# A change to a kernel

A Trainium2 kernel in Tile. Each change is traced through the code before it is run; then its result is given, and at the end why.

## The inputs

From the reference program:

~~~python
D_MODEL = 2048
BATCH = 1
SEQ = 512
DEPTH = 1
CHUNK = 64
EPS = 1e-6
MIN_FORGET = 1e-30
A_VAL = 128
A_KEY = 128
A_VW = D_MODEL // 2
A_HEADS = A_VW // A_VAL
A_KW = A_HEADS * A_KEY
B_WIDTH = D_MODEL // 2
B_WINDOWS = (2, 4, 8, 16)
B_GROUPS = len(B_WINDOWS)
B_GW = B_WIDTH // B_GROUPS
IN_SIZES = (A_KW, A_KW, A_VW, A_VW, B_WIDTH, B_WIDTH, D_MODEL, D_MODEL)
IN_COLS = sum(IN_SIZES)
IN_SPLITS = [int(v) for v in np.cumsum(IN_SIZES)[:-1]]
kernel_name = "hybrid_hgrn2_pool_gated_trunk"
_drawn_inputs = setup_inputs
def setup_inputs(seed: int = 0) -> dict:
    key = jax.random.key(seed)
    ks = jax.random.split(key, 16)
    nrm = jax.random.normal
    f32 = jnp.float32
    return {
        "x": nrm(ks[0], (BATCH, SEQ, D_MODEL), f32),
        "c": nrm(ks[1], (BATCH, D_MODEL), f32),
        "w_ada": nrm(ks[2], (DEPTH, D_MODEL, 3 * D_MODEL), f32) * (0.5 * D_MODEL ** -0.5),
        "b_ada": nrm(ks[3], (DEPTH, 3 * D_MODEL), f32) * 0.02,
        "norm_pre": 1.0 + 0.1 * nrm(ks[4], (DEPTH, D_MODEL), f32),
        "norm_post": 1.0 + 0.1 * nrm(ks[5], (DEPTH, D_MODEL), f32),
        "w_in": nrm(ks[6], (DEPTH, D_MODEL, IN_COLS), f32) * D_MODEL ** -0.5,
        "lower_bounds": nrm(ks[7], (DEPTH, A_KW), f32),
        "hgrn_norm": 1.0 + 0.1 * nrm(ks[8], (DEPTH, A_VW), f32),
        "pool_w": nrm(ks[9], (DEPTH, B_GROUPS, B_GW, B_GW), f32) * B_GW ** -0.5,
        "pool_scale": 1.0 + 0.1 * nrm(ks[10], (DEPTH, B_WIDTH), f32),
        "w_proj_a": nrm(ks[11], (DEPTH, A_VW, D_MODEL), f32) * A_VW ** -0.5,
        "w_proj_b": nrm(ks[12], (DEPTH, B_WIDTH, D_MODEL), f32) * B_WIDTH ** -0.5,
        "w_out": nrm(ks[13], (DEPTH, D_MODEL, D_MODEL), f32) * D_MODEL ** -0.5,
    }
def setup_inputs(seed=0):
    import zlib
    import numpy as np
    out = dict(_drawn_inputs(seed))
    spreads = {}
    factors = {}
    for name, (base, spread) in spreads.items():
        noise = np.random.default_rng([zlib.crc32(name.encode()), seed]).standard_normal(out[name].shape)
        drawn = base * np.exp(spread * noise) if base else spread * noise
        out[name] = __import__('jax').numpy.asarray(drawn.astype(out[name].dtype))
    for name, factor in factors.items():
        out[name] = (out[name] * factor).astype(out[name].dtype)
    return out
~~~

## The kernel

This version passes the check below. Lines that stand in the diff are not repeated here, as marked.

~~~python
# ... lines 1 to 4 stand in the diff
from concourse.masks import make_identity
from concourse._compat import with_exitstack
F32 = mybir.dt.float32
F32R = mybir.dt.float32r
I32 = mybir.dt.int32
AF = mybir.ActivationFunctionType
ALU = mybir.AluOpType
P = 128
D = 2048
S = 512
KT = D // P
TT = S // P
NH = 8
EPS = 1e-6
# ... lines 19 to 24 stand in the diff
@with_exitstack
def trunk(ctx, tc, x, c, w_ada, b_ada, norm_pre, norm_post, w_in, lower_bounds, hgrn_norm,
          pool_w, pool_scale, w_proj_a, w_proj_b, w_out, out):
    nc = tc.nc
    x, w_ada, w_in, out = x[0], w_ada[0], w_in[0], out[0]
    pool_w, w_proj_a, w_proj_b, w_out = pool_w[0], w_proj_a[0], w_proj_b[0], w_out[0]
    const = ctx.enter_context(tc.tile_pool(name="const", bufs=1))
    act = ctx.enter_context(tc.tile_pool(name="act", bufs=1))
    ring = ctx.enter_context(tc.tile_pool(name="ring", bufs=1))
    small = ctx.enter_context(tc.tile_pool(name="small", bufs=2))
    dram = ctx.enter_context(tc.tile_pool(name="dram", bufs=1, space=bass.MemoryType.DRAM))
    ps = ctx.enter_context(tc.tile_pool(name="ps", bufs=4, space=bass.MemoryType.PSUM))
    pg = ctx.enter_context(tc.tile_pool(name="pg", bufs=4, space=bass.MemoryType.PSUM))
    def t_h(name, dt=F32R):
        return act.tile([P, S], dt, tag="h", bufs=32, name=name)
    def t_s(name, dt=F32):
        return act.tile([P, S], dt, tag="s", bufs=32, name=name)
    def t_w(name, n=S, dt=F32):
        return act.tile([P, 528], dt, tag="w", bufs=10, name=name)[:, :n]
    def t_ps(name):
        return ps.tile([P, S], F32, tag="ps", name=name)
    def t_pg(name):
        return pg.tile([P, S], F32, tag="pg", name=name)
    last_load = [None]
    def load(dst, src):
        if last_load[0] is None:
            d = nc.sync.dma_start(dst, src)
        else:
            with tc.issue_after(last_load[0]):
# ... lines 54 to 61 stand in the diff
    nc.vector.memset(ones, 1.0)
    ones_v = const.tile([P, P], F32R, name="ones_v")
    nc.vector.tensor_scalar(ones_v, ones, 1.0 / P, None, op0=ALU.mult)
    eps_t = const.tile([P, 1], F32, name="eps_t")
    nc.vector.memset(eps_t, EPS)
    scan_mask = const.tile([P, S], F32, name="scan_mask")
    nc.vector.memset(scan_mask, 1.0)
    nc.vector.memset(scan_mask.rearrange("p (c t) -> p c t", t=CH)[:, :, 0:1], 0.0)
# ... lines 70 to 78 stand in the diff
                                pattern=[[-step, nb], [0, m]], channel_multiplier=1)
# ... lines 80 to 89 stand in the diff
        (R_C, R_NP, c), (R_NP, R_SH, norm_pre), (R_SH, R_LB, b_ada[:, 0:2 * D]),
        (R_LB, R_HN, lower_bounds), (R_HN, R_PS, hgrn_norm), (R_PS, NR, pool_scale),
    ):
        nc.scalar.dma_start(vec_in[r0:r1, :], src.rearrange("o (r p) -> (o r) p", p=P))
    def w_piece(name, src, k0, nk, c0, n, eng=None):
        raw = ring.tile([P, nk, n], F32, tag="raw", bufs=4, name=f"{name}_raw")
        load(raw, src[k0 * P:(k0 + nk) * P, c0:c0 + n].rearrange("(k p) n -> p k n", p=P))
# ... lines 97 to 103 stand in the diff
        last_hi[0] = ins_of(nc.scalar.copy(hi, src))
# ... lines 105 to 113 stand in the diff
    nc.vector.tensor_copy(vec, vp[:, :NR])
    c_act = const.tile([P, KT], F32, name="c_act")
    nc.scalar.activation(c_act, vec[:, R_C:R_NP], AF.Silu)
    lb_raw = vec[:, R_LB:R_HN]
    lb = const.tile([P, NH], F32, name="lb")
    oml = const.tile([P, NH], F32, name="oml")
    lb_e = const.tile([P, NH], F32, name="lb_e")
    lb_r = const.tile([P, NH], F32, name="lb_r")
    lb_m = const.tile([P, NH], F32, name="lb_m")
    nc.vector.tensor_copy(lb_m, lb_raw)
    nc.vector.tensor_sub(lb_e, lb_raw, lb_m)
    nc.scalar.activation(lb_e, lb_e, AF.Exp)
    nc.vector.reciprocal(lb_r, lb_e)
    nc.vector.tensor_mul(lb_e, lb_e, lb_r)
    nc.vector.tensor_sub(lb, lb_e, lb_e)
    nc.vector.tensor_scalar(oml, lb, -1.0, 1.0, op0=ALU.mult, op1=ALU.add)
    ada_acc = {}
    def ada_sum(k, k0, n, src):
        if k < 2:
            ada_acc[k0, k] = t_w(f"ada_acc_{k0}_{k}", n)
        acc = ada_acc[k0, k % 2]
        if k < 2:
            nc.vector.tensor_scalar(acc, src, c_act[:, k:k + 1], None, op0=ALU.mult)
        else:
            nc.vector.scalar_tensor_tensor(acc, src, c_act[:, k:k + 1], acc, op0=ALU.mult, op1=ALU.add)
        if k == KT - 1:
            nc.vector.tensor_add(acc, acc, ada_acc[k0, 0])
            ada_acc[k0] = acc
    def ada(k0, nk, rows=range(KT)):
        n = 2 * nk * P
        for k in rows:
            a = (t_h(f"ada_{k0}_{k}", F32) if k0 < 4 else t_s(f"ada_{k0}_{k}"))[:, :n]
            load(a.rearrange("p (s n) -> p s n", s=2),
                 w_ada[k * P:(k + 1) * P, 0:2 * D].rearrange("p (s n) -> p s n", s=2)[:, :, k0 * P:(k0 + nk) * P])
            ada_sum(k, k0, n, a)
    for kr in range(0, KT, 4):
        a0 = ring.tile([P, 4, 2, P], F32, tag="raw", bufs=4, name=f"ada_0_{kr}")
        for i in range(2):
            load(a0[:, :, i], w_ada[kr * P:(kr + 4) * P, i * D:i * D + P].rearrange("(r p) n -> p r n", p=P))
        for r in range(4):
            ada_sum(kr + r, 0, 2 * P, a0[:, r].rearrange("p s n -> p (s n)"))
    xq = [[t_s(f"x_{t}_{j}") for j in range(4)] for t in range(TT)]
    for t in range(TT):
        for j in range(4):
            load(xq[t][j], x[t * P:(t + 1) * P, j * S:(j + 1) * S])
    def rstd_of(ssum, n, tag, r):
        v = small.tile([P, 1], F32, tag=f"{tag}_v", name=f"{tag}_v")
        r0 = small.tile([P, 1], F32, tag=f"{tag}_r", name=f"{tag}_r")
        y = small.tile([P, 1], F32, tag=f"{tag}_y", name=f"{tag}_y")
        nc.vector.tensor_scalar(v, ssum, 1.0 / n, EPS, op0=ALU.mult, op1=ALU.add)
        nc.scalar.activation(r0, v, AF.Sqrt)
        nc.vector.reciprocal(r0, r0)
        nc.vector.scalar_tensor_tensor(y, r0, r0, v, op0=ALU.mult, op1=ALU.mult)
        nc.vector.tensor_scalar(y, y, -0.5, 1.5, op0=ALU.mult, op1=ALU.add)
        nc.vector.tensor_mul(r, r0, y)
    g_base = const.tile([P, KT], F32, name="g_base")
    nc.vector.scalar_tensor_tensor(g_base, vec[:, R_SC:R_LB], 1.0, vec[:, R_NP:R_SH], op0=ALU.add, op1=ALU.mult)
    warm = small.tile([P, 1], F32, tag="warm", name="warm")
    nc.scalar.activation(warm, lb_e[:, 0:1], AF.Sqrt)
    ssx = const.tile([P, TT, 4], F32, name="ssx")
    rx = const.tile([P, TT], F32, name="rx")
    diag = [const.tile([P, P], F32, name=f"diag_{t}") for t in range(TT)]
    with tc.high_priority():
        for t in range(TT):
            for j in range(4):
                junk = t_w(f"junk_{t}_{j}")
                nc.scalar.activation(junk, xq[t][j], AF.Square, accum_out=ssx[:, t, j:j + 1])
            s1 = small.tile([P, 1], F32, tag="s1", name=f"ssx_{t}")
            nc.vector.reduce_sum(s1, ssx[:, t], axis=mybir.AxisListType.X)
            rstd_of(s1, D, "rx", rx[:, t:t + 1])
            rx_done = nc.vector.tensor_scalar(diag[t], ident, rx[:, t:t + 1], None, op0=ALU.mult)
    hh, hl = [None] * KT, [None] * KT
    def make_h(k0, nk):
        acc = ada_acc[k0]
        mp = t_pg(f"mod_ps_{k0}")
        for i in range(2 * nk):
            nc.tensor.matmul(mp[:, i:i + 1], acc[:, i * P:(i + 1) * P], ones[:, 0:1], start=True, stop=True)
        sh = const.tile([P, nk], F32, name=f"sh_{k0}")
        g = const.tile([P, nk], F32, name=f"g_{k0}")
        for r in range(nk):
            k = k0 + r
            nc.scalar.activation(g[:, r:r + 1], mp[:, nk + r:nk + r + 1], AF.Identity,
                                 scale=vec[:, R_NP + k:R_NP + k + 1], bias=g_base[:, k:k + 1])
            nc.scalar.activation(sh[:, r:r + 1], mp[:, r:r + 1], AF.Identity, bias=vec[:, R_SH + k:R_SH + k + 1])
        for r in range(nk):
            k = k0 + r
            tp = t_pg(f"xT_{k}")
            for t in range(TT):
                o, xs = tp[:, t * P:(t + 1) * P], xq[t][k // 4][:, (k % 4) * P:(k % 4 + 1) * P]
                if k < 4:
                    nc.tensor.matmul(o, xs, diag[t], start=True, stop=True)
                else:
                    nc.tensor.transpose(o, xs, ident)
            hf = t_w(f"hf_{k}")
            nc.scalar.activation(hf, tp, AF.Identity, scale=g[:, r:r + 1], bias=sh[:, r:r + 1])
            hh[k], hl[k] = split(f"h_{k}", hf, t_h, nc.gpsimd)
    def cols(name, src, k0, nk, c0, xh, xl, outs, k_first, k_last, eng=None):
        cols_mm(w_piece(name, src, k0, nk, c0, P * len(outs), eng), k0, nk, xh, xl, outs, k_first, k_last)
    def cols_mm(w, k0, nk, xh, xl, outs, k_first, k_last):
        wh, wl = w
        for m, o in enumerate(outs):
            for r in range(nk):
                k = k0 + r
                mm3(o, wh[:, r, m * P:(m + 1) * P], wl[:, r, m * P:(m + 1) * P],
                    xh[k], xl[k], k == k_first, k == k_last)
    def proj2(name, src, nk, c0, xh, xl, outs):
        for k0 in range(0, nk, 4):
            cols(f"{name}_{k0}", src, k0, 4, c0, xh, xl, outs, 0, nk - 1)
    def in2(name, c0):
        outs = [t_ps(f"{name}_ps0"), t_ps(f"{name}_ps1")]
        proj2(name, w_in, KT, c0, hh, hl, outs)
        return outs
    a_raw, q_t, v_t = [None] * NH, [None] * NH, [[None] * TT for _ in range(2)]
    def evac_f(h, p):
        a_raw[h] = t_s(f"a_{h}")
        nc.scalar.copy(a_raw[h], p)
    def evac_q(h, p):
        q_t[h] = t_s(f"q_{h}")
        nc.scalar.activation(q_t[h], p, AF.Silu)
    def v_half(i):
        outs = [t_ps(f"v_{i}_ps{t}") for t in range(TT)]
        for k0 in range(0, KT, 2):
            wh, wl = w_piece(f"v_{i}_{k0}", w_in, k0, 2, OFF_V + i * S, S)
            for r in range(2):
# ... lines 238 to 246 stand in the diff
                nc.scalar.copy(v_t[i][t], outs[t])
            else:
                nc.vector.tensor_copy(v_t[i][t], outs[t])
    y_dram = [dram.tile([NH, P, S], F32, name="ya_dram"), dram.tile([NH, P, S], F32, name="yb_dram")]
    sz_a = [None] * NH
    o_sb = [None] * NH
    def hgrn(h):
        lb_h, oml_h = lb[:, h:h + 1], oml[:, h:h + 1]
        sg = t_w(f"sg_{h}")
        nc.scalar.activation(sg, a_raw[h], AF.Sigmoid)
        kk = t_w(f"k_{h}")
        nc.scalar.activation(kk, a_raw[h], AF.Sigmoid, scale=-1.0)
        nc.vector.tensor_scalar(kk, kk, oml_h, None, op0=ALU.mult)
        nc.vector.tensor_scalar(sg, sg, oml_h, lb_h, op0=ALU.mult, op1=ALU.add)
        nc.vector.tensor_scalar(sg, sg, MIN_FORGET, None, op0=ALU.max)
        l1 = t_w(f"l1_{h}")
        nc.vector.tensor_scalar(l1, sg, 1.0 / LN_SPLIT, None, op0=ALU.min)
        nc.vector.tensor_scalar(sg, sg, 1.0 / LN_SPLIT, None, op0=ALU.max)
        nc.scalar.activation(l1, l1, AF.Ln, scale=LN_SPLIT)
        nc.scalar.activation(sg, sg, AF.Ln)
        nc.vector.tensor_add(l1, l1, sg)
        v2 = lambda t: t.rearrange("p (b two) -> p b two", two=2)
        kp, qp = t_w(f"kp_{h}"), t_w(f"qp_{h}")
        nc.scalar.activation(v2(kp)[:, :, 0], v2(l1)[:, :, 1], AF.Exp, scale=0.5)
        nc.scalar.activation(v2(kp)[:, :, 1], v2(l1)[:, :, 1], AF.Exp, scale=-0.5)
        q = q_t[h]
        nc.vector.tensor_mul(v2(qp)[:, :, 0], v2(q)[:, :, 0], v2(kp)[:, :, 1])
        nc.vector.tensor_mul(v2(qp)[:, :, 1], v2(q)[:, :, 1], v2(kp)[:, :, 0])
        nc.vector.tensor_mul(kp, kk, kp)
        L = sg
# ... lines 277 to 323 stand in the diff
        nc.vector.tensor_sub(R.rearrange("p (c t) -> p c t", t=CH), Lc[:, :, CH - 1:CH].to_broadcast([P, 8, CH]), Lc)
        nc.scalar.activation(R, R, AF.Exp)
        G = small.tile([P, 2, 8], F32, tag="G", name=f"G_{h}")
        nc.gpsimd.memset(G, 0.0)
        T4 = T.rearrange("p (a b) -> p a b", b=4)
        G4 = G[:, 0].rearrange("p (a b) -> p a b", b=4)
        nc.gpsimd.tensor_copy(G4[:, :, 0], T4[:, :, 1])
        nc.gpsimd.tensor_copy(G4[:, :, 3], T4[:, :, 2])
        nc.gpsimd.tensor_copy(G[:, 1, 2:3], T[:, 3:4])
        nc.gpsimd.tensor_add(G[:, 1, 1:2], G[:, 1, 2:3], T[:, 2:3])
        nc.gpsimd.tensor_add(G[:, 1, 0:1], G[:, 1, 1:2], T[:, 1:2])
        nc.gpsimd.tensor_copy(G[:, 1, 5:6], T[:, 4:5])
# ... lines 336 to 390 stand in the diff
        sz_a[h] = sz
    def finish_a(h):
        y = o_sb[h]
        nc.vector.scalar_tensor_tensor(y, y, vec[:, R_HN + h:R_HN + h + 1], sz_a[h], op0=ALU.mult, op1=ALU.mult)
        nc.gpsimd.dma_start(y_dram[0][h], y)
    pooled = [None] * NH
    def pool_tile(i, p):
        w = WINDOWS[i // 2]
        v = t_w(f"vb_{i}", 528)
        nc.vector.memset(v[:, 0:16], 0.0)
        nc.scalar.copy(v[:, 16:528], p)
        cur, n, lo = v, 1, 0
        while n < w:
            nxt = t_w(f"vb_{i}_{n}", 528)
            lo += n
            nc.vector.tensor_add(nxt[:, lo:528], cur[:, lo:528], cur[:, lo - n:528 - n])
            cur, n = nxt, 2 * n
        if w > 1:
            nc.vector.scalar_tensor_tensor(cur[:, 16:16 + w - 1], cur[:, 16:16 + w - 1], float(w),
                                           inv_pos[:, 0:w - 1], op0=ALU.mult, op1=ALU.mult)
        pl = t_w(f"pl_{i}")
        nc.vector.scalar_tensor_tensor(pl, cur[:, 16:528], 1.0 / w, v[:, 16:528], op0=ALU.mult, op1=ALU.subtract)
        pooled[i] = split(f"pl_{i}", pl, t_s)
    def pool_group(gi, zp):
        hi, lo = w_piece(f"pw_{gi}", pool_w[gi], 0, 2, 0, 256)
        for m in range(2):
            i = 2 * gi + m
            sz = t_w(f"szb_{i}")
            nc.scalar.activation(sz, zp[m], AF.Silu)
            mx = t_pg(f"mix_{i}")
            for k in range(2):
                ph, pl = pooled[2 * gi + k]
                mm3(mx, hi[:, k, m * P:(m + 1) * P], lo[:, k, m * P:(m + 1) * P], ph, pl, k == 0, k == 1)
            y = t_w(f"yb_{i}")
            nc.vector.scalar_tensor_tensor(y, mx, vec[:, R_PS + i:R_PS + i + 1], sz, op0=ALU.mult, op1=ALU.mult)
            nc.gpsimd.dma_start(y_dram[1][i], y)
    gate = [None] * 4
    def gate_rows(j, k):
        if k == 0:
            gate[j] = t_w(f"gate_{j}")
        t = t_w(f"gw_{j}_{k}")
        load(t, w_ada[k * P:(k + 1) * P, 2 * D + j * S:2 * D + (j + 1) * S])
        if k == 0:
            nc.vector.tensor_scalar(gate[j], t, c_act[:, 0:1], None, op0=ALU.mult)
        else:
            nc.vector.scalar_tensor_tensor(gate[j], t, c_act[:, k:k + 1], gate[j], op0=ALU.mult, op1=ALU.add)
    def gate_finish(j):
        acc = gate[j]
        br = t_w(f"bg_{j}")
        load(br[0:1, :], b_ada[:, 2 * D + j * S:2 * D + (j + 1) * S])
        nc.vector.tensor_add(acc[0:1, :], acc[0:1, :], br[0:1, :])
# ... lines 442 to 448 stand in the diff
    gp = nc.gpsimd
    def banks(name):
        return [t_ps(f"{name}_{i}") for i in range(4)], [t_pg(f"{name}_{i}") for i in range(4, 6)]
    saved = {"A": [None] * 6, "B": [None] * 6}
    def w_part(name, k0, k1):
        return [w_piece(f"{name}_{k0}_{i}", w_in, k0, k1 + 1 - k0, c0, n * P, gp)
                for i, (c0, n) in enumerate({"A": A, "B": B}[name])]
    def mm_part(name, w, banks_, k0, k1, k_first, k_last):
        for i in range(2):
            cols_mm(w[i], k0, k1 + 1 - k0, hh, hl, banks_[i], k_first, k_last)
    def spill(name, banks_):
        for i, p in enumerate(banks_[0] + banks_[1]):
            if saved[name][i] is None:
                saved[name][i] = t_s(f"saved_{name}_{i}")
                nc.scalar.copy(saved[name][i], p)
            else:
                nc.vector.tensor_add(saved[name][i], p, saved[name][i])
    def x_scale(j):
        for t in range(TT):
            nc.scalar.activation(xq[t][j], xq[t][j], AF.Copy, scale=rx[:, t:t + 1])
    runs = [("A", (0, 0), (1, 2)), ("B", (0, 0), (1, 2), (3, 4)), ("A", (3, 4), (5, 6)), ("B", (5, 6), (7, 8)),
            ("A", (7, 8), (9, 10)), ("B", (9, 10), (11, 12)), ("A", (11, 12), (13, 14), (15, 15)), ("B", (13, 14), (15, 15))]
    chunks = [(r[0], k0, k1, r[1][0], r[-1][1]) for r in runs for k0, k1 in r[1:]]
    H0, H1 = range(KT // 2), range(KT // 2, KT)
    ada_at = {0: [(1, range(KT))], 1: [(3, H0)], 2: [(3, H1)], 3: [(5, H0)], 4: [(5, H1)], 5: [(7, H0)], 6: [(7, H1)],
              7: [(9, H0)], 8: [(9, H1)], 9: [(11, H0)], 10: [(11, H1)], 11: [(13, H0)], 12: [(13, H1)], 13: [(15, range(KT))]}
    h_at = {0: 0, 1: 1, 3: 3, 5: 5, 7: 7, 9: 9, 11: 11, 13: 13, 14: 15}
    scale_at = {2: 1, 5: 2, 9: 3}
    w_next = w_part("A", 0, 0)
    for n, (name, k0, k1, k_first, k_last) in enumerate(chunks):
        w, w_ins = w_next, last_w[0]
        for k, rows in ada_at.get(n, ()):
            with tc.issue_after(ins_of(rx_done)):
                ada(k, 1 if k == 15 else 2, rows)
        if n + 1 < len(chunks):
            w_next = w_part(*chunks[n + 1][:3])
        if n in h_at:
            with tc.issue_after(w_ins) if n > 1 else nullcontext():
                make_h(h_at[n], 1 if h_at[n] in (0, 15) else 2)
        if n in scale_at:
            with tc.issue_after(last_hi[0]):
                x_scale(scale_at[n])
        if k0 == k_first:
            p = banks(f"g0_{n}")
        mm_part(name, w, p, k0, k1, k_first, k_last)
        if k1 == k_last:
            spill(name, p)
    for i in range(4):
        a_raw[i], a_raw[4 + i] = saved["A"][i], saved["B"][i]
    for i in range(2):
# ... lines 499 to 526 stand in the diff
            if (m + 2) % 8 == 0:
                gate_finish((b * KT + m) // 8)
            for r in range(2):
                sig[b][m + r] = t_s(f"sig{b}_{m + r}")
                nc.scalar.activation(sig[b][m + r], o2[r], AF.Sigmoid)
    yh, yl = [[None] * NH, [None] * NH], [[None] * NH, [None] * NH]
    for b in range(2):
        for k in range(NH):
            y = t_w(f"y{b}_{k}")
            nc.gpsimd.dma_start(y, y_dram[b][k])
            yh[b][k], yl[b][k] = split(f"y{b}_{k}", y, t_h)
    mh, ml = [None] * KT, [None] * KT
    for m in range(0, KT, 2):
        pa = [t_ps(f"pa_{m}"), t_ps(f"pa_{m + 1}")]
        proj2(f"pa{m}", w_proj_a, NH, m * P, yh[0], yl[0], pa)
        pb = [t_pg(f"pb_{m}"), t_pg(f"pb_{m + 1}")]
        proj2(f"pb{m}", w_proj_b, NH, m * P, yh[1], yl[1], pb)
        for r in range(2):
            sa, sb = sig[0][m + r], sig[1][m + r]
            nc.vector.tensor_mul(sa, pa[r], sa)
            nc.vector.tensor_mul(sb, pb[r], sb)
            mg = t_w(f"mg_{m + r}")
            nc.vector.tensor_add(mg, sa, sb)
            mh[m + r], ml[m + r] = split(f"m_{m + r}", mg, t_s)
    og = [[None] * 4 for _ in range(TT)]
    xr = [[None] * 4 for _ in range(TT)]
    ss = [const.tile([P, 4], F32, name=f"ss_{t}") for t in range(TT)]
    def out_cols(j, split_k, done):
        alloc = t_ps if j % 2 == 0 else t_pg
# ... lines 556 to 564 stand in the diff
            for t in range(TT):
                for r in range(2):
                    mm(t, k + r, r, w)
        rest = [(k, piece(k)) for k in range(split_k, KT, 2)]
        for t in range(TT):
            for k, w in rest:
                for r in range(2):
                    mm(t, k + r, r, w)
            junk = t_w(f"ojunk_{j}_{t}")
            nc.scalar.activation(junk, outs[t], AF.Square, accum_out=ss[t][:, j:j + 1])
            og[t][j] = t_h(f"og_{t}_{j}", F32)
            nc.vector.tensor_mul(og[t][j], outs[t], gate[j])
            done(t)
    def finish(t):
        s1 = small.tile([P, 1], F32, tag="s1", name=f"s1_{t}")
        nc.vector.reduce_sum(s1, ss[t], axis=mybir.AxisListType.X)
        ro = small.tile([P, 1], F32, tag="ro", name=f"ro_{t}")
        rstd_of(s1, D, "ro", ro)
        for j in range(4):
            if j == 0:
                nc.gpsimd.tensor_scalar(og[t][j], og[t][j], ro, 1.0, op0=ALU.mult, op1=ALU.mult)
                nc.gpsimd.tensor_add(og[t][j], og[t][j], xr[t][j])
            else:
                nc.vector.scalar_tensor_tensor(og[t][j], og[t][j], ro, xr[t][j], op0=ALU.mult, op1=ALU.add)
            nc.sync.dma_start(out[t * P:(t + 1) * P, j * S:(j + 1) * S], og[t][j])
    for j in range(3):
        out_cols(j, KT, lambda t: None)
    for t in range(TT):
        for j in range(4):
            xr[t][j] = t_h(f"xr_{t}_{j}", F32)
            nc.gpsimd.dma_start(xr[t][j], x[t * P:(t + 1) * P, j * S:(j + 1) * S])
    out_cols(3, KT // 2, finish)
_INS = ["x", "c", "w_ada", "b_ada", "norm_pre", "norm_post", "w_in", "lower_bounds", "hgrn_norm",
        "pool_w", "pool_scale", "w_proj_a", "w_proj_b", "w_out"]
_OUTS = [((1, 512, 2048), "float32")]
def kernel(**inputs):
    import numpy as _np
    import concourse.bacc as _bacc
    import concourse.tile as _tile
    from concourse import mybir as _mybir
    from concourse.bass_utils import run_bass_kernel_spmd as _run
    nc = _bacc.Bacc("TRN2", target_bir_lowering=False, num_devices=1)
    arrays, args = {}, []
    for name in _INS:
        a = _np.ascontiguousarray(inputs[name])
        arrays[f"in_{name}_dram"] = a
        args.append(nc.dram_tensor(f"in_{name}_dram", a.shape, _mybir.dt.from_np(a.dtype), kind="ExternalInput").ap())
    for i, (shape, dtype) in enumerate(_OUTS):
        dt = _mybir.dt.from_np(_np.dtype(dtype))
        args.append(nc.dram_tensor(f"out_{i}_dram", shape, dt, kind="ExternalOutput").ap())
    with _tile.TileContext(nc) as tc:
        trunk(tc, *args)
    r = _run(nc, [arrays], core_ids=[0])
    got = tuple(r.results[0][f"out_{i}_dram"] for i in range(len(_OUTS)))
    return got[0]
~~~

## The check

Each version is built for the chip and then run in the instruction-level simulator with its race detector on. The run must end, and the outputs must be finite and agree with the reference within bounds. A version can fail by a data race, a semaphore race, a deadlock, NaN or inf, wrong values, a read of memory that it has not written, or a refusal by the build. The simulator fills memory that was never written with NaN and refuses most reads of bytes that still belong to an earlier tile. Tile gives a tile its slot at its first write; tiles of one tag take their slots in the order in which the code first writes them, while other ready work may be reordered; a deadlock over slots is found when the kernel is built.

## Change 1, to the kernel above

~~~diff
--- before.py
+++ after.py
@@ -1,4 +1,5 @@
 from contextlib import ExitStack, nullcontext
+from itertools import cycle
 import concourse.bass as bass
 import concourse.tile as tile
 from concourse import mybir
@@ -19,6 +20,7 @@
 MIN_FORGET = 1e-30
 CH = 64
 LN_SPLIT = 2.0**50
+D0, D1, D2, D3, D4, D5, D6 = 20, 10, 12, 10, 6, 5, 6
 WINDOWS = (2, 4, 8, 16)
 OFF_Q, OFF_F, OFF_V, OFF_ZA = 0, 1024, 2048, 3072
 OFF_VB, OFF_ZB, OFF_GA, OFF_GB = 4096, 5120, 6144, 8192
@@ -54,8 +56,33 @@
                 d = nc.sync.dma_start(dst, src)
         last_load[0] = ins_of(d)
     last_hi, last_w = [None], [None]
+    turn = cycle((0, 1))
     def ins_of(d):
         return getattr(d, "ins", d)
+    in_order, last_mm = [False], [None]
+    def matmul(o, lhsT, rhs, start, stop):
+        if in_order[0] and last_mm[0] is not None:
+            with tc.issue_after(last_mm[0]):
+                d = nc.tensor.matmul(o, lhsT, rhs, start=start, stop=stop)
+        else:
+            d = nc.tensor.matmul(o, lhsT, rhs, start=start, stop=stop)
+        last_mm[0] = ins_of(d)
+    def transpose(o, src):
+        with tc.issue_after(last_mm[0]):
+            last_mm[0] = ins_of(nc.tensor.transpose(o, src, ident))
+    steps, wait, heads_done = [], [0], []
+    def tick(n=1):
+        wait[0] -= n
+        while steps and wait[0] <= 0:
+            try:
+                wait[0] += next(steps[0])
+            except StopIteration:
+                steps.pop(0)
+        if not steps:
+            wait[0] = 0
+    def finish_heads(n):
+        while steps and len(heads_done) < n:
+            tick(1)
     ident = const.tile([P, P], F32, name="ident")
     make_identity(nc, ident)
     ones = const.tile([P, P], F32, name="ones")
@@ -70,9 +97,8 @@
     inv_pos = const.tile([P, 16], F32, name="inv_pos")
     for i in range(16):
         nc.gpsimd.memset(inv_pos[:, i:i + 1], 1.0 / (i + 1))
-    def band_mask(name, step, lo, hi, m):
-        nb = CH // m
-        t = const.tile([P, CH], F32, name=name)
+    def band_mask(name, step, lo, hi, m, nb):
+        t = const.tile([P, nb * m], F32, name=name)
         nc.gpsimd.memset(t, 1.0)
         v = t.rearrange("p (b r) -> p b r", r=m)
         nc.gpsimd.affine_select(out=v, in_=v, compare_op=ALU.is_ge, fill=0.0, base=-lo,
@@ -80,10 +106,11 @@
         nc.gpsimd.affine_select(out=v, in_=v, compare_op=ALU.is_ge, fill=0.0, base=hi,
                                 pattern=[[step, nb], [0, m]], channel_multiplier=-1)
         return t
-    masks = {m: band_mask(f"mask_{m}", 2 * m, 0, m - 1, m) for m in (2, 4, 8, 16)}
+    masks = {m: [band_mask(f"mask_{m}_{i}", 4 * m, i * m, i * m + m - 1, (3 - i) * m, P // (4 * m)) for i in range(3)]
+             for m in (2, 8)}
     mask_pair = const.tile([P, P], F32, name="mask_pair")
     for i in range(2):
-        nc.gpsimd.tensor_copy(mask_pair.rearrange("p (b two) -> p b two", two=2)[:, :, i], band_mask(f"mask_pair_{i}", 2, 0, i, 1))
+        nc.gpsimd.tensor_copy(mask_pair.rearrange("p (b two) -> p b two", two=2)[:, :, i], band_mask(f"mask_pair_{i}", 2, 0, i, 1, CH))
     vec_in = const.tile([96, P], F32, name="vec_in")
     R_C, R_NP, R_SH, R_SC, R_LB, R_HN, R_PS, NR = 0, 16, 32, 48, 64, 72, 80, 88
     for r0, r1, src in (
@@ -97,7 +124,7 @@
         hi = ring.tile([P, nk, n], F32R, tag="whi", bufs=4, name=f"{name}_hi")
         lo = ring.tile([P, nk, n], F32R, tag="wlo", bufs=4, name=f"{name}_lo")
         last_w[0] = ins_of(nc.scalar.copy(hi, raw))
-        (eng or nc.vector).tensor_sub(lo, raw, hi.bitcast(F32))
+        (eng or (nc.gpsimd if steps and next(turn) else nc.vector)).tensor_sub(lo, raw, hi.bitcast(F32))
         return hi, lo
     def split(name, src, alloc, eng=None):
         hi, lo = alloc(f"{name}_hi", F32R), alloc(f"{name}_lo", F32R)
@@ -105,9 +132,11 @@
         (eng or nc.vector).tensor_sub(lo, src, hi.bitcast(F32))
         return hi, lo
     def mm3(o, wh, wl, xh, xl, first, last):
-        nc.tensor.matmul(o, wh, xh, start=first, stop=False)
-        nc.tensor.matmul(o, wh, xl, start=False, stop=False)
-        nc.tensor.matmul(o, wl, xh, start=False, stop=last)
+        matmul(o, wh, xh, first, False)
+        matmul(o, wh, xl, False, False)
+        matmul(o, wl, xh, False, last)
+        if in_order[0]:
+            tick()
     vp = t_pg("vec_ps")
     nc.tensor.transpose(vp[:, :NR], vec_in[:NR, :], ident[:NR, :NR])
     vec = const.tile([P, NR], F32, name="vec")
@@ -238,9 +267,10 @@
                 k = k0 + r
                 for t in range(TT):
                     sl = slice(t * P, (t + 1) * P)
-                    nc.tensor.matmul(outs[t], hh[k][:, sl], wh[:, r], start=k == 0, stop=False)
-                    nc.tensor.matmul(outs[t], hh[k][:, sl], wl[:, r], start=False, stop=False)
-                    nc.tensor.matmul(outs[t], hl[k][:, sl], wh[:, r], start=False, stop=k == KT - 1)
+                    matmul(outs[t], hh[k][:, sl], wh[:, r], k == 0, False)
+                    matmul(outs[t], hh[k][:, sl], wl[:, r], False, False)
+                    matmul(outs[t], hl[k][:, sl], wh[:, r], False, k == KT - 1)
+                    tick()
         for t in range(TT):
             v_t[i][t] = t_s(f"v_{i}_{t}")
             if t % 2:
@@ -277,47 +307,63 @@
         nc.vector.tensor_tensor_scan(L, scan_mask, l1, 0.0, op0=ALU.mult, op1=ALU.add)
         sd = t_w(f"sd_{h}")
         nc.gpsimd.memset(sd, 0.0)
-        def level_mm(o, ktile, qsel):
-            for cc in range(TT):
-                nc.tensor.matmul(o[:, cc], ktile[:, cc * P:(cc + 1) * P], qsel(cc), start=True, stop=True)
+        sc = sd.rearrange("p (c t) -> p c t", c=TT)
+        def quarter_operands(m):
+            nb = P // (4 * m)
+            E = t_w(f"E_{h}_{m}")
+            Er, Lr = (t.rearrange("p (b r) -> p b r", r=m) for t in (E, L))
+            nc.vector.tensor_sub(Er, Lr[:, :, m - 1:m].to_broadcast([P, S // m, m]), Lr)
+            nc.scalar.activation(E, E, AF.Exp)
+            nc.vector.tensor_mul(E, kk, E)
+            qs = []
+            for half in range(2):
+                qt = t_w(f"qs_{h}_{m}_{half}", 384)
+                sl = slice(half * 256, half * 256 + 256)
+                Lv, qv = (t[:, sl].rearrange("p (c b n) -> p c b n", c=2, n=4 * m) for t in (L, q))
+                dst = [qt.rearrange("p (c t) -> p c t", c=2)[:, :, c0:c0 + w * 32].rearrange("p c (b n) -> p c b n", n=w * m)
+                       for c0, w in ((0, 3), (96, 2), (160, 1))]
+                for i in range(3):
+                    nc.vector.tensor_sub(dst[i], Lv[:, :, :, (i + 1) * m:],
+                                         Lv[:, :, :, (i + 1) * m - 1:(i + 1) * m].to_broadcast([P, 2, nb, (3 - i) * m]))
+                nc.scalar.activation(qt, qt, AF.Exp)
+                for i in range(3):
+                    nc.vector.tensor_mul(dst[i], qv[:, :, :, (i + 1) * m:], dst[i])
+                qs.append(qt)
+            return E, qs
+        def quarter_scores(m, E, qs):
+            nb = P // (4 * m)
+            for half in range(2):
+                o = t_pg(f"lv_{h}_{m}_{half}")[:, :384].rearrange("p (c t) -> p c t", c=2)
+                for c in range(2):
+                    cc = 2 * half + c
+                    matmul(o[:, c], E[:, cc * P:(cc + 1) * P], qs[half][:, c * 192:(c + 1) * 192], True, True)
+                sv = sc[:, 2 * half:2 * half + 2].rearrange("p c (b n) -> p c b n", n=4 * m)
+                for i, (c0, w) in enumerate(((0, 3), (96, 2), (160, 1))):
+                    nc.vector.copy_predicated(
+                        sv[:, :, :, (i + 1) * m:],
+                        masks[m][i].rearrange("p (b n) -> p b n", n=w * m).bitcast(I32).unsqueeze(1).to_broadcast([P, 2, nb, w * m]),
+                        o[:, :, c0:c0 + w * 32].rearrange("p c (b n) -> p c b n", n=w * m))
+        E2 = quarter_operands(2)
+        yield D0
         po = t_pg(f"po_{h}")
-        level_mm(po.rearrange("p (c t) -> p c t", c=TT), kp, lambda cc: qp[:, cc * P:(cc + 1) * P])
-        nc.vector.copy_predicated(sd.rearrange("p (c t) -> p c t", c=TT),
-                                  mask_pair.bitcast(I32).unsqueeze(1).to_broadcast([P, TT, P]),
+        for cc in range(TT):
+            sl = slice(cc * P, (cc + 1) * P)
+            matmul(po[:, sl], kp[:, sl], qp[:, sl], True, True)
+        nc.vector.copy_predicated(sc, mask_pair.bitcast(I32).unsqueeze(1).to_broadcast([P, TT, P]),
                                   po.rearrange("p (c t) -> p c t", c=TT))
-        pair = None
-        for li, m in enumerate((2, 4, 8, 16, 32)):
-            nb = S // (2 * m)
-            Lv = L.rearrange("p (b two r) -> p b two r", two=2, r=m)
-            ref = Lv[:, :, 0, m - 1:m].to_broadcast([P, nb, m])
-            E = t_w(f"E_{h}_{m}")
-            Ev = E.rearrange("p (b two r) -> p b two r", two=2, r=m)
-            nc.vector.tensor_sub(Ev[:, :, 0, :], ref, Lv[:, :, 0, :])
-            nc.vector.tensor_sub(Ev[:, :, 1, :], Lv[:, :, 1, :], ref)
-            nc.scalar.activation(E, E, AF.Exp)
-            qs = t_w(f"qs_{h}_{m}")
-            qv = q.rearrange("p (b two r) -> p b two r", two=2, r=m)
-            nc.vector.tensor_mul(qs[:, :S // 2].rearrange("p (b r) -> p b r", r=m), qv[:, :, 1, :], Ev[:, :, 1, :])
-            if li % 2 == 0:
-                pair = t_pg(f"lv_{h}_{m}").rearrange("p (e c t) -> p e c t", e=2, c=TT)
-            o = pair[:, li % 2]
-            if m < 32:
-                nc.vector.tensor_mul(E, kk, E)
-                level_mm(o, E, lambda cc: qs[:, cc * CH:(cc + 1) * CH])
-                nc.vector.copy_predicated(
-                    sd.rearrange("p (c b two r) -> p c b two r", c=TT, two=2, r=m)[:, :, :, 1, :],
-                    masks[m].rearrange("p (b r) -> p b r", r=m).bitcast(I32).unsqueeze(1).to_broadcast([P, TT, CH // m, m]),
-                    o.rearrange("p c (b r) -> p c b r", r=m))
-            else:
-                ks = t_w(f"ks_{h}", S // 2)
-                nc.vector.tensor_mul(ks.rearrange("p (b r) -> p b r", r=m),
-                                     kk.rearrange("p (b two r) -> p b two r", two=2, r=m)[:, :, 0, :], Ev[:, :, 0, :])
-                for cc in range(TT):
-                    sl = slice(cc * CH, (cc + 1) * CH)
-                    nc.tensor.matmul(o[:CH, cc], ks[:, sl], qs[:, sl], start=True, stop=True)
-                sv = sd.rearrange("p (c b two r) -> p c b two r", c=TT, two=2, r=m)
-                for b in range(2):
-                    nc.vector.tensor_copy(sv[b * CH:b * CH + m, :, b, 1, :], o[b * m:(b + 1) * m, :, b * m:(b + 1) * m])
+        E8 = quarter_operands(8)
+        yield D1
+        quarter_scores(2, *E2)
+        m = 32
+        Lv, qv, kv = (t.rearrange("p (b two r) -> p b two r", two=2, r=m) for t in (L, q, kk))
+        ref = Lv[:, :, 0, m - 1:m].to_broadcast([P, 8, m])
+        E = t_w(f"E_{h}_{m}")
+        Ev = E.rearrange("p (two b r) -> p two b r", two=2, r=m)
+        nc.vector.tensor_sub(Ev[:, 0], ref, Lv[:, :, 0, :])
+        nc.vector.tensor_sub(Ev[:, 1], Lv[:, :, 1, :], ref)
+        nc.scalar.activation(E, E, AF.Exp)
+        nc.vector.tensor_mul(Ev[:, 0], kv[:, :, 0, :], Ev[:, 0])
+        nc.vector.tensor_mul(Ev[:, 1], qv[:, :, 1, :], Ev[:, 1])
         Lc = L.rearrange("p (c t) -> p c t", t=CH)
         T = Lc[:, :, CH - 1]
         R = t_w(f"R_{h}")
@@ -336,55 +382,70 @@
         nc.gpsimd.tensor_add(G[:, 1, 6:7], G[:, 1, 5:6], T[:, 5:6])
         nc.gpsimd.tensor_add(G[:, 1, 7:8], G[:, 1, 6:7], T[:, 6:7])
         nc.scalar.activation(G, G, AF.Exp)
-        A = L
+        A = t_w(f"A_{h}")
         nc.scalar.activation(A, L, AF.Exp)
         nc.vector.tensor_mul(A, q, A)
         nc.vector.tensor_mul(R, kk, R)
-        o = pair[:, 1]
-        for cc in range(TT):
-            nc.tensor.matmul(o[:CH, cc], R[:, cc * P:cc * P + CH], A[:, cc * P + CH:(cc + 1) * P], start=True, stop=True)
-        nc.vector.tensor_copy(sd.rearrange("p (c t) -> p c t", c=TT)[:CH, :, CH:], o[:CH])
-        X = t_w(f"X_{h}")
+        yield D2
+        quarter_scores(8, *E8)
         def scaled(dst, src, c0, g):
             nc.vector.tensor_mul(dst.rearrange("p (c t) -> p c t", t=CH),
                                  src[:, c0 * CH:c0 * CH + dst.shape[1]].rearrange("p (c t) -> p c t", t=CH),
                                  G[:, g, c0:c0 + dst.shape[1] // CH].unsqueeze(2).to_broadcast([P, dst.shape[1] // CH, CH]))
+        X, Y = t_w(f"X_{h}"), t_w(f"Y_{h}")
+        scaled(Y[:, 0:256], R, 0, 1)
+        scaled(Y[:, 256:512], A, 4, 1)
         scaled(X[:, 0:128], R, 0, 0)
         scaled(X[:, 128:256], A, 2, 0)
         scaled(X[:, 256:384], R, 4, 0)
         scaled(X[:, 384:512], A, 6, 0)
-        Y = t_w(f"Y_{h}")
-        scaled(Y[:, 0:256], R, 0, 1)
-        scaled(Y[:, 256:512], A, 4, 1)
-        so = [t_w(f"so0_{h}", 384), t_w(f"so1_{h}", 384)]
-        far = [t_pg(f"far0_{h}"), t_pg(f"far1_{h}")]
-        nc.tensor.matmul(far[0][:, 0:128], X[:, 0:128], X[:, 128:256], start=True, stop=True)
-        nc.tensor.matmul(far[0][:, 128:384], Y[:, 0:128], Y[:, 256:512], start=True, stop=True)
-        nc.tensor.matmul(far[1][:, 0:256], Y[:, 128:256], Y[:, 256:512], start=True, stop=True)
-        nc.tensor.matmul(far[1][:, 256:384], X[:, 256:384], X[:, 384:512], start=True, stop=True)
-        nc.scalar.copy(so[0], far[0][:, :384])
-        nc.vector.tensor_copy(so[1], far[1][:, :384])
+        yield D3
+        pair = t_pg(f"lv_{h}_32").rearrange("p (e c t) -> p e c t", e=2, c=TT)
+        for cc in range(TT):
+            sl = slice(cc * CH, (cc + 1) * CH)
+            matmul(pair[:CH, 0, cc], E[:, sl], E[:, 256 + cc * CH:256 + (cc + 1) * CH], True, True)
+            matmul(pair[:CH, 1, cc], R[:, cc * P:cc * P + CH], A[:, cc * P + CH:(cc + 1) * P], True, True)
+        sv = sd.rearrange("p (c b two r) -> p c b two r", c=TT, two=2, r=m)
+        for b in range(2):
+            nc.vector.tensor_copy(sv[b * CH:b * CH + m, :, b, 1, :], pair[b * m:(b + 1) * m, 0, :, b * m:(b + 1) * m])
+        nc.vector.tensor_copy(sc[:CH, :, CH:], pair[:CH, 1])
+        far = t_pg(f"far_{h}")
+        matmul(far[:, 0:128], X[:, 0:128], X[:, 128:256], True, True)
+        matmul(far[:, 128:256], X[:, 256:384], X[:, 384:512], True, True)
+        for i in range(2):
+            transpose(far[:, 256 + i * P:256 + (i + 1) * P], Y[:, i * P:(i + 1) * P])
+        so = t_w(f"so_{h}")
+        nc.scalar.copy(so, far)
+        yield D4
+        V = [v_t[h // 4][t][:, (h % 4) * P:(h % 4 + 1) * P] for t in range(TT)]
+        sp = t_pg(f"state_{h}")[:, :P]
+        for i in range(2):
+            matmul(sp, so[:, 256 + i * P:256 + (i + 1) * P], V[i], i == 0, i == 1)
+        st = t_w(f"state_{h}_sb", P)
+        nc.scalar.copy(st, sp)
+        yield D5
         op = t_pg(f"o_{h}")
-        V = [v_t[h // 4][t][:, (h % 4) * P:(h % 4 + 1) * P] for t in range(TT)]
-        nc.tensor.matmul(op[:, 0:128], V[0], sd[:, 0:128], start=True, stop=False)
-        nc.tensor.matmul(op[:, 128:512], V[0], so[0], start=False, stop=False)
-        nc.tensor.matmul(op[:, 128:256], V[1], sd[:, 128:256], start=False, stop=False)
-        nc.tensor.matmul(op[:, 256:512], V[1], so[1][:, 0:256], start=False, stop=False)
-        nc.tensor.matmul(op[:, 256:384], V[2], sd[:, 256:384], start=False, stop=False)
-        nc.tensor.matmul(op[:, 384:512], V[2], so[1][:, 256:384], start=False, stop=False)
-        nc.tensor.matmul(op[:, 384:512], V[3], sd[:, 384:512], start=False, stop=True)
+        matmul(op[:, 0:128], V[0], sd[:, 0:128], True, False)
+        matmul(op[:, 128:256], V[0], so[:, 0:128], False, False)
+        matmul(op[:, 128:256], V[1], sd[:, 128:256], False, False)
+        matmul(op[:, 256:384], V[2], sd[:, 256:384], False, False)
+        matmul(op[:, 384:512], V[2], so[:, 128:256], False, False)
+        matmul(op[:, 384:512], V[3], sd[:, 384:512], False, False)
+        matmul(op[:, 256:512], st, Y[:, 256:512], False, True)
         o = t_s(f"o_{h}")
         nc.scalar.copy(o, op)
         sq = t_w(f"sq_{h}")
         nc.scalar.activation(sq, op, AF.Square)
         sqh, sql = split(f"sq_{h}", sq, lambda name, dt: t_w(name, S, dt))
+        yield D6
         ms = t_pg(f"ms_{h}")
-        nc.tensor.matmul(ms, ones_v, sqh, start=True, stop=False)
-        nc.tensor.matmul(ms, ones_v, sql, start=False, stop=True)
+        matmul(ms, ones_v, sqh, True, False)
+        matmul(ms, ones_v, sql, False, True)
         nc.scalar.activation(sq, ms, AF.Sqrt, bias=eps_t)
         nc.vector.reciprocal(sq, sq)
         nc.vector.tensor_mul(o, o, sq)
         o_sb[h] = o
+        heads_done.append(h)
     def gate_a(h, p):
         sz = t_w(f"sza_{h}")
         nc.scalar.activation(sz, p, AF.Silu)
@@ -442,7 +503,7 @@
         np_b = t_w(f"npost_{j}")
         load(np_b, norm_post[:, j * S:(j + 1) * S].to_broadcast([P, S]))
         gp = t_pg(f"gate_ps_{j}")
-        nc.tensor.matmul(gp, ones, acc, start=True, stop=True)
+        matmul(gp, ones, acc, True, True)
         nc.vector.tensor_mul(acc, gp, np_b)
     A = [(OFF_F, 4), (OFF_Q, 2)]
     B = [(OFF_F + S, 4), (OFF_Q + 256, 2)]
@@ -499,28 +560,32 @@
         for n, q in ((i, saved["A"][4 + i]), (2 + i, saved["B"][4 + i])):
             q_t[n] = q
             nc.scalar.activation(q, q, AF.Silu)
+    in_order[0] = True
     v_half(0)
-    hgrn(0)
-    for n, h in enumerate((4, 6)):
+    steps += [hgrn(h) for h in range(4)]
+    for h in (4, 6):
         o2 = in2(f"q{h}", OFF_Q + h * P)
         evac_q(h, o2[0]); evac_q(h + 1, o2[1])
-        hgrn(1 + n)
     v_half(1)
-    hgrn(3)
+    steps += [hgrn(h) for h in range(4, NH)]
     for gi in range(4):
         o2 = in2(f"vb{gi}", OFF_VB + gi * 256)
         pool_tile(2 * gi, o2[0]); pool_tile(2 * gi + 1, o2[1])
         o2 = in2(f"zb{gi}", OFF_ZB + gi * 256)
         pool_group(gi, o2)
-        hgrn(4 + gi)
     for h in range(0, NH, 2):
         o2 = in2(f"za{h}", OFF_ZA + h * P)
         gate_a(h, o2[0]); gate_a(h + 1, o2[1])
-        finish_a(h); finish_a(h + 1)
+        if h < 6:
+            finish_heads(h + 2)
+            finish_a(h); finish_a(h + 1)
     sig = [[None] * KT, [None] * KT]
     for b, off in ((0, OFF_GA), (1, OFF_GB)):
         for m in range(0, KT, 2):
             o2 = in2(f"g{b}_{m}", off + m * P)
+            if (b, m) == (0, 2):
+                finish_heads(NH)
+                finish_a(6); finish_a(7)
             for n in range(4):
                 i = (b * KT + m) * 2 + n
                 gate_rows(i // KT, i % KT)
@@ -556,9 +621,9 @@
         outs = [alloc(f"out_{j}_{t}") for t in range(TT)]
         def mm(t, k, r, w):
             sl = slice(t * P, (t + 1) * P)
-            nc.tensor.matmul(outs[t], mh[k][:, sl], w[0][:, r], start=k == 0, stop=False)
-            nc.tensor.matmul(outs[t], mh[k][:, sl], w[1][:, r], start=False, stop=False)
-            nc.tensor.matmul(outs[t], ml[k][:, sl], w[0][:, r], start=False, stop=k == KT - 1)
+            matmul(outs[t], mh[k][:, sl], w[0][:, r], k == 0, False)
+            matmul(outs[t], mh[k][:, sl], w[1][:, r], False, False)
+            matmul(outs[t], ml[k][:, sl], w[0][:, r], False, k == KT - 1)
         piece = lambda k: w_piece(f"wo_{j}_{k}", w_out, k, 2, j * S, S)
         for k in range(0, split_k, 2):
             w = piece(k)
~~~

### Trace

1. The hunks, in order.
 - Imports and D0..D6 = 20, 10, 12, 10, 6, 5, 6: host-side pacing.
 - `matmul`, `transpose`, `tick`, `finish_heads`: PE ordering edges and stepping of generators.
 - `band_mask` takes `nb`. `masks` holds three tiles each for m = 2 and 8 (96, 64, 32 columns). `mask_pair` passes `CH`.
 - `w_piece`: the `lo` subtraction alternates GpSimd and Vector while `steps` is nonempty.
 - `mm3`, `v_half`: ordered matmuls plus ticks.
 - `hgrn`: a generator; quarter levels 2 and 8, binary levels 32 and 64, then `far_`, `state_`, `st`; tags "w" (10) and "pg" (4).
 - `gate_finish`, `out_cols`: ordered matmuls.
 - Main body: `steps` replaces direct calls; `finish_a` of heads 6 and 7 moves after `g0_2`.

2. Pacing by hand. The first tick makes `wait` = -1, starts head 0 and leaves 19. Delays sum to 69, so head h starts at tick 69h (head 0 at 1). Its later stages come at +20, +30, +42, +52, +58, +63, +69. Ticks in code: q4 1-32, q6 33-64, `v_half(1)` 65-128. Each pool group is 32 + 32 + 4 = 68, so the groups cover 129-400. The za calls cover 401-528, and g0_0 covers 529-560. Is any operand still `None` when its stage runs? Head 4 starts at 276. Its q was evacuated at 32 and `v_t[1]` at 128. Head 7 ends at 552. `finish_a(0)` at 432 finds six heads done, `finish_a(4)` at 496 finds seven, and 6 and 7 run after `finish_heads(NH)`. Closed. `hgrn` calls `matmul`, never `mm3`, so `next` is never re-entered.

3. Masks. For m = 2, i = 1: step 8, lo 2, hi 3, inner 4, nb 16, so 64 columns. The band keeps partitions 8b+2 and 8b+3, the key quarter. m = 8, i = 2 gives step 32, lo 16, hi 23, inner 8, nb 4, so 32 columns. `mask_pair` still gets nb = 64. The later view `"p (b n) -> p b n", n=w * m` has w = 3-i, the same inner size.

4. Quarter operands. A half has 256 columns as c=2, b=P/(4m), n=4m. The three destinations take 96 + 64 + 32 = 192 columns per c, filling all 384 before Exp. The key factor is exp(L_end - L_k); the query factor is exp(L_q - L_end), with L_end at `(i + 1) * m - 1`. The product is the needed decay. Could an exponent be positive? L decreases within each 64-token chunk, and no 8 or 32 block crosses a chunk, so both exponents are at most zero. No inf.

5. Coverage of `sd`: pairs inside 2, quarters of 2 inside 8, quarters of 8 inside 32, halves of 32 inside 64, halves of 64 inside 128. These are disjoint and complete, over `nc.gpsimd.memset(sd, 0.0)`. `E` for m = 32 is stored keys first (0-255), queries at 256. The matmul takes 64 columns of each per cc, and the copy picks the diagonal blocks. `pair` is 2×4×64 = 512 columns, one bank; only partitions :64 are written and only those are read.

6. Far part. `far` gets tile 0→1 and 2→3 scores and two transposes of Y, 512 columns in all. Nothing there accumulates, so clearing written-bits does no harm; the Trainium skill's PSUM page says `first_mm` clears bits and not data. `state` sums YᵀV over tiles 0 and 1 with start on i = 0. Orientation: lhsT [t, dk], rhs [t, dv] gives [dk, dv]; then `st` with `Y[:, 256:512]` gives [dv, query]. G row 1 has zeros at 3 and 4, so Y's keys reach the end of chunk 3 and its queries start at chunk 4.

7. `op` accumulation: start on columns 0:128 clears the whole bank's bits; 128:256, 256:384 and 384:512 are first overwritten, then added to. The last matmul adds over 256:512, where both pieces are already set. Could the start move behind another? `in_order[0] = True` precedes every head and chains each matmul. Closed. Groups interleaved by ticks sit in separate banks, since every PSUM tile is a full bank.

8. Slots of tag "w", held at each yield: D0 L, kk, kp, qp, sd, E2, two qs = 8. D1 loses kp and qp and gains three = 9. D2 holds sd, E8, two qs, E32, R, A = 7. D3 holds sd, E32, R, A, X, Y = 6. D4 holds sd, Y, so. D5 adds st. Building E8 while 8 are held needs kp and qp back; the `po` matmuls stand before it in PE order and need no new "w" slot.

9. Does a pool tile meet a full ring? At tick 160 head 2 (start 138) is in D1 with 9 held. `v` takes the tenth; `nxt` waits for E2. The releasing matmuls come at 168, after eight zb0 steps. Those need PSUM slots, which `v_half(1)` gave back, and do not need `pooled`. `pooled` is first read by PE at 193, so no cycle. Tick 228 (head 3, D1, release at 237) is alike. Tick 296 has head 4 just in D1, release at 306, with w = 8 needing three live. Tick 364 has head 5 in D0 with 8 held; `v` and `nxt_1` fit, and the third waits for `po`, issued after one zb3 step at 365.

10. Stages inside `pool_group`: head 2's +58 falls at 196 and head 5's +52 at 397. Each adds a single w tile (`st` or `so`) beside `sz`; room exists.

11. Gate tiles: at 432 and 496 a head in D0 holds 8, plus two `sza` = 10, and `finish_a` frees both with no new w tile. At 528 head 7 holds 6 plus 2; `so` at 535 makes 9. `gate_rows` starts after 552, so only the two `sza` remain beside gate and gw tiles. The load chain puts gw loads before the g0_2 weights, and their slots wait only on earlier PE work.

12. Tag "s" at tick 160: a_raw 5, q 6, v 8, o 2, pooled 4 = 25 of 32. The 32 `sig` tiles complete only after all o tiles are released; `finish_a(6); finish_a(7)` come before `sig[0][2]`.

13. Space in bytes. h and s 65536 each, w 10×2112 = 21120, ring 3×4×4096 = 49152: 201344. const with 32-byte padding is about 10240, small about 704. The total is 212288 against 212992. The change adds 1536 - 1024 = 512. It fits, narrowly; the limit is the skill's approximate 208 KiB.

14. Legality: GpSimd's `lo` subtraction reads and writes only SBUF. `copy_predicated` has one PSUM input. `transpose` writes fp32 to PSUM. The fp32 operands of `st`, `so` and `Y` were all written before the matmul.

15. Weighing: no fault found. The riskiest access is the pool tile's slot wait at ticks 160 and 228 under forced PE order. It is closed by `quarter_scores(2, *E2)` running during the zb matmuls, before `pool_group` reads `pooled`. Space is the second risk. The forecast is a pass.

Verdict before the run: it passes the check (chance of passing: 82 in 100).

### Result

The version passed the check.

## Why change 1 passed

A near version deadlocked:

~~~text
DeadlockException: Deadlock detected!
Tile gate_0_5272 (needed by I-5275, InstTensorScalarPtr from kernel.py::496) is waiting for a slot of tag 'w' of pool 'act' (bufs=10); all of that tag's slots are held by E_7_2_5157, E_7_8_5231, gw_0_0_5273, k_7_5136, qs_7_2_0_5161, qs_7_2_1_5169, qs_7_8_0_5235, qs_7_8_1_5243, sd_7_5155, sg_7_5134.
If the tiles on a line above must be live at the same time, raise bufs= for their tag or give some of them another tag.
  line 679, in kernel: with _tile.TileContext(nc) as tc:
~~~

From that version to this one:

~~~diff
--- before.py
+++ after.py
@@ -21,6 +21,5 @@
 CH = 64
 LN_SPLIT = 2.0**50
-ZA_AT = 8
-D0, D1, D2, D3, D4, D5, D6 = 12, 10, 10, 10, 6, 5, 6
+D0, D1, D2, D3, D4, D5, D6 = 20, 10, 12, 10, 6, 5, 6
 WINDOWS = (2, 4, 8, 16)
 OFF_Q, OFF_F, OFF_V, OFF_ZA = 0, 1024, 2048, 3072
@@ -575,15 +574,17 @@
         o2 = in2(f"zb{gi}", OFF_ZB + gi * 256)
         pool_group(gi, o2)
+    for h in range(0, NH, 2):
+        o2 = in2(f"za{h}", OFF_ZA + h * P)
+        gate_a(h, o2[0]); gate_a(h + 1, o2[1])
+        if h < 6:
+            finish_heads(h + 2)
+            finish_a(h); finish_a(h + 1)
     sig = [[None] * KT, [None] * KT]
     for b, off in ((0, OFF_GA), (1, OFF_GB)):
         for m in range(0, KT, 2):
-            if (b, m) == (0, ZA_AT):
-                for h in range(0, NH, 2):
-                    o2 = in2(f"za{h}", OFF_ZA + h * P)
-                    finish_heads(h + 2)
-                    for i in range(2):
-                        gate_a(h + i, o2[i])
-                        finish_a(h + i)
             o2 = in2(f"g{b}_{m}", off + m * P)
+            if (b, m) == (0, 2):
+                finish_heads(NH)
+                finish_a(6); finish_a(7)
             for n in range(4):
                 i = (b * KT + m) * 2 + n
~~~

The easiest place to break is the full ring of tag 'w' (10 slots) when `gate_rows` starts. In the near version the delays sum to 59, so head 7 starts at tick 413, builds `E_7_8` at 425 and would run `quarter_scores(2, *E2)` at 435. With `ZA_AT = 8` the za calls came later, so g0_0 ended at tick 432, between the two. Head 7 then held nine slots, and `gw_0_0` took the tenth. That is exactly the ten holders in the message, and `gate_0` got none.

The likely cycle, from the code: `gw_0_0` is freed only by the instruction that first writes `gate_0`. The next gw load needs a slot too. The g0_2 weight loads stand behind it through `issue_after(last_load[0])`. Head 7's releasing matmuls stand behind g0_2 matmuls through `issue_after(last_mm[0])`.

This version puts the za loop before the g loop. Its 128 steps move the end of g0_0 to tick 560, while head 7 (start 483, delays 69) ends at 552. Only two `sza` tiles then stand beside the gate tiles. The earlier full moments, after the vb calls, are safe because the zb weights do not need the waiting pool tiles. The rule is in the message: a tile waits while all ten slots are held.

On a chip. No chip run of this version is shown, and a pass in the simulator leaves that open.

The trace in hindsight. The forecast was right. Step 11 decided it: "`gate_rows` starts after 552, so only the two `sza` remain", together with step 8's count of 9 tiles at D1, which the near version's holder list confirms name by name. Step 15 ranked the pool tile's wait above the gate tiles, where the near version broke, but step 11 had closed that place. Step 13's narrow space total is settled: the build accepted it. The slot waits at ticks 160 and 228 did not deadlock.

To carry over. When generator stages are paced by matmul ticks, count the slots held at each yield and recompute which yield is current where another user of the same tag begins, above all where its loads stand ahead of the weights that the releasing matmuls wait behind.
